# Activation transposes moved from TensorE and PSUM to DMA transposes on the SP queue, with a small staging ring and one shared state buffer

A Trainium2 kernel in raw Bass for eight cores, reviewed for correctness before it was run.

## The reference

~~~python
import jax, jax.numpy as jnp
from jax import lax
import numpy as np
D_MODEL = 1024
BATCH = 8
SEQ = 2048
DEPTH = 1
DEC_BATCH = 128
DEC_SEQ = 8
PAST_LEN = 16384
PAGE_SIZE = 128
MIX_WIDTH = D_MODEL
CONV_DIM = MIX_WIDTH // 2
CONV_GROUPS = 8
CONV_K = 3
HEADS_B = 8
HEAD_DIM_B = (MIX_WIDTH - CONV_DIM) // HEADS_B
CHUNK_DIM = HEADS_B * HEAD_DIM_B
CHUNK = 128
D_FF = ((8 * D_MODEL // 3 + 127) // 128) * 128
PLE_DIM = 256
IN_COLS = 3 * CONV_DIM + 2 * CHUNK_DIM
EPS = 1e-6
kernel_name = "hymba_conv_gmlp_macaron_step"
def rmsnorm(x, g):
    xf = x.astype(jnp.float32)
    y = xf * lax.rsqrt(jnp.mean(xf * xf, axis=-1, keepdims=True) + EPS)
    return (y * g.astype(jnp.float32)).astype(x.dtype)
def swiglu(x, w_gate, w_up, w_down):
    return (jax.nn.silu(x @ w_gate) * (x @ w_up)) @ w_down
def causal_dwconv(prev, z, w):
    L = z.shape[1]
    full = jnp.concatenate([prev, z], axis=1)
    y = sum(w[k] * full[:, k:k + L] for k in range(CONV_K))
    return y, full[:, full.shape[1] - (CONV_K - 1):]
def chunk_spatial_mix(v, w_s, b_s):
    B, L, H, D = v.shape
    n_chunks = -(-L // CHUNK)
    pad = n_chunks * CHUNK - L
    vp = jnp.pad(v, ((0, 0), (0, pad), (0, 0), (0, 0))).reshape(B, n_chunks, CHUNK, H, D)
    causal = jnp.tril(jnp.ones((CHUNK, CHUNK), dtype=bool))
    wm = jnp.where(causal[None], w_s, jnp.zeros_like(w_s))
    out = jnp.einsum('hts,bcshd->bcthd', wm, vp) + b_s.T[None, None, :, :, None]
    return out.reshape(B, n_chunks * CHUNK, H, D)[:, :L]
def layer(x, p_emb, conv_prev,
          ffn1_pre_g, ffn1_post_g, ffn1_w_gate, ffn1_w_up, ffn1_w_down,
          mix_pre_g, mix_post_g, w_in, conv_w, v_norm_g, w_s, b_s, out_g_a, out_g_b, w_out,
          ffn2_pre_g, ffn2_post_g, ffn2_w_gate, ffn2_w_up, ffn2_w_down,
          ple_w_gate, ple_w_proj, ple_post_g):
    B, L, _ = x.shape
    h = x + 0.5 * rmsnorm(swiglu(rmsnorm(x, ffn1_pre_g), ffn1_w_gate, ffn1_w_up, ffn1_w_down), ffn1_post_g)
    n = rmsnorm(h, mix_pre_g)
    proj = n @ w_in
    o = 0
    b_a = proj[..., o:o + CONV_DIM]; o += CONV_DIM
    c_a = proj[..., o:o + CONV_DIM]; o += CONV_DIM
    h_a = proj[..., o:o + CONV_DIM]; o += CONV_DIM
    u = proj[..., o:o + CHUNK_DIM]; o += CHUNK_DIM
    v = proj[..., o:o + CHUNK_DIM]
    conv_out, new_conv = causal_dwconv(conv_prev, c_a * h_a, conv_w)
    y_a = b_a * conv_out
    v_n = rmsnorm(v.reshape(B, L, HEADS_B, HEAD_DIM_B), v_norm_g)
    mixed = chunk_spatial_mix(v_n, w_s, b_s)
    y_b = (u.reshape(B, L, HEADS_B, HEAD_DIM_B) * mixed).reshape(B, L, CHUNK_DIM)
    n_cur = ((L - 1) % CHUNK) + 1
    v_cur = v_n[:, L - n_cur:]
    y = jnp.concatenate([rmsnorm(y_a, out_g_a), rmsnorm(y_b, out_g_b)], axis=-1) @ w_out
    h = h + rmsnorm(y, mix_post_g)
    h = h + 0.5 * rmsnorm(swiglu(rmsnorm(h, ffn2_pre_g), ffn2_w_gate, ffn2_w_up, ffn2_w_down), ffn2_post_g)
    gate = jax.nn.sigmoid(h @ ple_w_gate)
    h = h + rmsnorm(gate * (p_emb @ ple_w_proj), ple_post_g)
    return h, new_conv, v_cur
def setup_inputs(seed: int = 0) -> dict:
    key = jax.random.key(seed)
    ks = iter(jax.random.split(key, 40))
    f32 = jnp.float32
    def nrm(shape, scale):
        return jax.random.normal(next(ks), shape, f32) * scale
    def gain(shape):
        return 1.0 + 0.05 * jax.random.normal(next(ks), shape, f32)
    d = {}
    d["x_prompt"] = nrm((BATCH, SEQ, D_MODEL), 1.0)
    d["x_sample"] = nrm((DEC_BATCH, DEC_SEQ, D_MODEL), 1.0)
    d["p_prompt"] = nrm((DEPTH, BATCH, SEQ, PLE_DIM), 1.0)
    d["p_sample"] = nrm((DEPTH, DEC_BATCH, DEC_SEQ, PLE_DIM), 1.0)
    d["state_conv"] = nrm((DEPTH, DEC_BATCH, CONV_K - 1, CONV_DIM), 1.0)
    d["ffn1_pre_g"] = gain((DEPTH, D_MODEL))
    d["ffn1_post_g"] = gain((DEPTH, D_MODEL))
    d["ffn1_w_gate"] = nrm((DEPTH, D_MODEL, D_FF), D_MODEL ** -0.5)
    d["ffn1_w_up"] = nrm((DEPTH, D_MODEL, D_FF), D_MODEL ** -0.5)
    d["ffn1_w_down"] = nrm((DEPTH, D_FF, D_MODEL), D_FF ** -0.5)
    d["mix_pre_g"] = gain((DEPTH, D_MODEL))
    d["mix_post_g"] = gain((DEPTH, D_MODEL))
    d["w_in"] = nrm((DEPTH, D_MODEL, IN_COLS), D_MODEL ** -0.5)
    d["conv_w"] = nrm((DEPTH, CONV_K, CONV_DIM), CONV_K ** -0.5)
    d["v_norm_g"] = gain((DEPTH, HEADS_B, HEAD_DIM_B))
    d["w_s"] = nrm((DEPTH, HEADS_B, CHUNK, CHUNK), CHUNK ** -0.5)
    d["b_s"] = 1.0 + nrm((DEPTH, HEADS_B, CHUNK), 0.1)
    d["out_g_a"] = gain((DEPTH, CONV_DIM))
    d["out_g_b"] = gain((DEPTH, CHUNK_DIM))
    d["w_out"] = nrm((DEPTH, MIX_WIDTH, D_MODEL), MIX_WIDTH ** -0.5)
    d["ffn2_pre_g"] = gain((DEPTH, D_MODEL))
    d["ffn2_post_g"] = gain((DEPTH, D_MODEL))
    d["ffn2_w_gate"] = nrm((DEPTH, D_MODEL, D_FF), D_MODEL ** -0.5)
    d["ffn2_w_up"] = nrm((DEPTH, D_MODEL, D_FF), D_MODEL ** -0.5)
    d["ffn2_w_down"] = nrm((DEPTH, D_FF, D_MODEL), D_FF ** -0.5)
    d["ple_w_gate"] = nrm((DEPTH, D_MODEL, D_MODEL), D_MODEL ** -0.5)
    d["ple_w_proj"] = nrm((DEPTH, PLE_DIM, D_MODEL), PLE_DIM ** -0.5)
    d["ple_post_g"] = gain((DEPTH, D_MODEL))
    return d
def reference(x_prompt, x_sample, p_prompt, p_sample, state_conv,
              ffn1_pre_g, ffn1_post_g, ffn1_w_gate, ffn1_w_up, ffn1_w_down,
              mix_pre_g, mix_post_g, w_in, conv_w, v_norm_g, w_s, b_s, out_g_a, out_g_b, w_out,
              ffn2_pre_g, ffn2_post_g, ffn2_w_gate, ffn2_w_up, ffn2_w_down,
              ple_w_gate, ple_w_proj, ple_post_g):
    hp, hs = x_prompt, x_sample
    conv_p_list, conv_s_list, vp_list, vs_list = [], [], [], []
    for i in range(DEPTH):
        w = (ffn1_pre_g[i], ffn1_post_g[i], ffn1_w_gate[i], ffn1_w_up[i], ffn1_w_down[i],
             mix_pre_g[i], mix_post_g[i], w_in[i], conv_w[i], v_norm_g[i], w_s[i], b_s[i],
             out_g_a[i], out_g_b[i], w_out[i],
             ffn2_pre_g[i], ffn2_post_g[i], ffn2_w_gate[i], ffn2_w_up[i], ffn2_w_down[i],
             ple_w_gate[i], ple_w_proj[i], ple_post_g[i])
        zeros_prev = jnp.zeros((hp.shape[0], CONV_K - 1, CONV_DIM), hp.dtype)
        hp, conv_p, v_p = layer(hp, p_prompt[i], zeros_prev, *w)
        hs, conv_s, v_s = layer(hs, p_sample[i], state_conv[i].astype(hs.dtype), *w)
        conv_p_list.append(conv_p)
        conv_s_list.append(conv_s)
        vp_list.append(v_p)
        vs_list.append(v_s)
    new_conv_prompt = jnp.stack(conv_p_list)
    new_conv_sample = jnp.stack(conv_s_list)
    chunk_v_prompt = jnp.stack(vp_list)
    chunk_v_sample = jnp.stack(vs_list)
    return (hp, hs, new_conv_prompt, new_conv_sample, chunk_v_prompt, chunk_v_sample)
~~~

## The kernel before

This version passed the check below.

~~~python
import numpy as np
import concourse.bass as bass
import concourse.mybir as mybir
from concourse.bass_utils import run_bass_kernel_spmd
F32 = mybir.dt.float32
BF16 = mybir.dt.bfloat16
AF = mybir.ActivationFunctionType
ALU = mybir.AluOpType
AX = mybir.AxisListType
NCORES = 8
D = 1024
FF = 2816
NFF = 22
SEQ = 2048
NSAMP = 128
NTOK = SEQ + NSAMP
WMAX = 1152
PLE = 256
EPS = 1e-6
NSLOT = 8
SLOT_EL = 4096
NFILL = 44
BIGF = 13824
G1PRE, G1POST, GMPRE, GMPOST, G2PRE, G2POST, GPLE = range(7)
NGAIN = 7
CW, CGV, CGA, CGB = 0, 12, 16, 20
NGC = 24
_COLLECT = None
_USED = None
class Ev:
    __slots__ = ("sem", "val", "key", "idx")
    def __init__(self, sem, val, key, idx=None):
        self.sem, self.val, self.key, self.idx = sem, val, key, idx
def _flat(evs, out):
    for e in evs:
        if e is None:
            continue
        if isinstance(e, (list, tuple)):
            _flat(e, out)
        else:
            out.append(e)
    return out
class Eng:
    def __init__(self, nc, e, name):
        self.e, self.name = e, name
        self.sem = nc.alloc_semaphore("sem_" + name)
        self.n = 0
        self.idx = 0
        self.seen = {}
    def wait(self, *evs):
        best = {}
        for ev in _flat(evs, []):
            if ev.key not in best or best[ev.key].val < ev.val:
                best[ev.key] = ev
        for ev in best.values():
            if self.seen.get(ev.key, 0) >= ev.val:
                continue
            self.e.wait_ge(ev.sem, ev.val)
            self.seen[ev.key] = ev.val
            if _COLLECT is not None and ev.idx is not None:
                _COLLECT.add((ev.key, ev.idx))
    def mark(self, ins):
        self.idx += 1
        if _USED is not None and (self.name, self.idx) not in _USED:
            return Ev(self.sem, self.n, self.name, self.idx)
        self.n += 1
        ins.then_inc(self.sem, 1)
        return Ev(self.sem, self.n, self.name, self.idx)
class DmaSem:
    def __init__(self, nc, name):
        self.sem = nc.alloc_semaphore(name)
        self.name = name
        self.n = 0
    def add(self, ins):
        self.n += 16
        ins.then_inc(self.sem, 16)
        return Ev(self.sem, self.n, self.name)
class Bank:
    def __init__(self, ap):
        self.t = ap
        self.free = []
class Pass:
    def __init__(self, idx, rows, tiles, sample):
        self.idx, self.rows, self.tiles, self.sample = idx, rows, tiles, sample
        self.nb = len(rows)
    def blocks(self, ti):
        c0, w = self.tiles[ti]
        return list(range(c0 // 128, (c0 + w) // 128))
PASSES = [
    Pass(0, [128 * b for b in range(8)] + [SEQ], [(0, 384), (384, 384), (768, 384)], 8),
    Pass(1, [1024 + 128 * b for b in range(8)], [(0, 512), (512, 512)], None),
]
def build_program():
    nc = bass.Bass("TRN2", target_bir_lowering=False)
    def din(name, shape):
        return nc.dram_tensor(name, list(shape), F32, kind="ExternalInput").ap()
    def dout(name, shape):
        return nc.dram_tensor(name, list(shape), F32, kind="ExternalOutput").ap()
    x_d = din("x", [NTOK, D])
    pT_d = din("pT", [128, 2, NTOK])
    sc_d = din("sc", [128, 4, 32])
    gain_d = din("gain", [NGAIN, D])
    gcol_d = din("gcol", [128, NGC])
    gv_d = din("gv", [1, 512])
    w_d = din("w", [NFILL, 128, SLOT_EL])
    wsT_d = din("wsT", [128, 8, 128])
    wsS_d = din("wsS", [128, 8, 8])
    bs_d = din("bs", [2, 4, 128])
    y_d = dout("y", [NTOK, D])
    ncp_d = dout("ncp", [128, 8])
    ncs_d = dout("ncs", [128, 128])
    cvp_d = dout("cvp", [128, 512])
    cvs_d = dout("cvs", [128, 512])
    SP = Eng(nc, nc.sync, "sp")
    PE = Eng(nc, nc.tensor, "pe")
    ACT = Eng(nc, nc.scalar, "act")
    DVE = Eng(nc, nc.vector, "dve")
    POOL = Eng(nc, nc.gpsimd, "pool")
    h_t = nc.alloc_sbuf_tensor("h", [128, 9, D], F32)
    nT_t = nc.alloc_sbuf_tensor("nT", [128, 8, WMAX], BF16)
    big_t = nc.alloc_sbuf_tensor("big", [128, 2 * BIGF], BF16)
    ring_t = nc.alloc_sbuf_tensor("ring", [128, NSLOT, SLOT_EL], BF16)
    gain_t = nc.alloc_sbuf_tensor("gains", [128, 3, D], F32)
    zsc_t = nc.alloc_sbuf_tensor("zsc", [128, 2, D], F32)
    sg_t = nc.alloc_sbuf_tensor("sg", [128, 2, 512], F32)
    ident_t = nc.alloc_sbuf_tensor("ident", [128, 128], BF16)
    ones_t = nc.alloc_sbuf_tensor("ones", [128, 128], BF16)
    wmT_t = nc.alloc_sbuf_tensor("wmT", [128, 8, 128], BF16)
    wmTs_t = nc.alloc_sbuf_tensor("wmTs", [128, 8, 128], BF16)
    bbc_t = nc.alloc_sbuf_tensor("bbc", [128, 4, 128], F32)
    gc_t = nc.alloc_sbuf_tensor("gc", [128, NGC], F32)
    st_t = nc.alloc_sbuf_tensor("st", [128, 16, 4], F32)
    sv_t = nc.alloc_sbuf_tensor("sv", [128, 4, 3, 8], F32)
    carry_t = nc.alloc_sbuf_tensor("carry", [128, 4, 2], F32)
    sct_t = nc.alloc_sbuf_tensor("sct", [128, 4, 32], F32)
    ncv_t = nc.alloc_sbuf_tensor("ncv", [128, 4, 32], F32)
    bigf = big_t[:].bitcast(F32)
    hmid = big_t[:, 0:NFF * WMAX].rearrange("p (j s) -> p j s", j=NFF)
    ZR, YAB, MIXO = 0, 4608, 9216
    pT_v = bigf[:, 12672:12672 + 1152].bitcast(BF16).rearrange("p (k s) -> p k s", k=2)
    def nb(b, j0):
        return hmid[:, j0:j0 + 8, b * 128:(b + 1) * 128]
    def nbx(i):
        o = 8192 + 512 * (i % 8)
        return bigf[:, o:o + 512].bitcast(BF16).rearrange("p (k s) -> p k s", k=8)
    def gb(b):
        return zsc_t[:, 0, :] if b == 8 else bigf[:, 1024 * b:1024 * (b + 1)]
    ps = [nc.alloc_psum_tensor("ps%d" % i, [128, 1024], F32) for i in range(4)]
    banks = [Bank(ps[i // 2][:, 512 * (i % 2):512 * (i % 2) + 512]) for i in range(8)]
    rot = {"all": 0, "pair": 0, "tp": 0}
    def get_bank():
        b = banks[rot["all"] % 8]
        rot["all"] += 1
        assert b.free is not None
        PE.wait(b.free)
        b.free = None
        return b
    def get_tp():
        b = banks[6 + rot["tp"] % 2]
        rot["tp"] += 1
        assert b.free is not None
        PE.wait(b.free)
        b.free = None
        return b
    def get_pair():
        i = rot["pair"] % 3
        rot["pair"] += 1
        lo, hi = banks[2 * i], banks[2 * i + 1]
        assert lo.free is not None and hi.free is not None
        PE.wait(lo.free, hi.free)
        lo.free = hi.free = None
        return ps[i], lo, hi
    def mm_group(out_ap, pairs, wait=None):
        PE.wait(wait)
        n = len(pairs)
        ins = None
        for i, (l, r) in enumerate(pairs):
            ins = nc.tensor.matmul(out_ap, l, r, start=(i == 0), stop=(i == n - 1))
        return PE.mark(ins)
    def act(wait, **kw):
        ACT.wait(wait)
        return ACT.mark(nc.scalar.activation(**kw))
    def stt(wait, out, in0, scalar, in1, op0=ALU.mult, op1=ALU.mult):
        DVE.wait(wait)
        return DVE.mark(nc.vector.scalar_tensor_tensor(out=out, in0=in0, scalar=scalar, in1=in1, op0=op0, op1=op1))
    def tt(wait, out, in0, in1, op):
        DVE.wait(wait)
        return DVE.mark(nc.vector.tensor_tensor(out=out, in0=in0, in1=in1, op=op))
    def copy_v(wait, out, in_):
        DVE.wait(wait)
        return DVE.mark(nc.vector.tensor_copy(out, in_))
    slot_sem = [DmaSem(nc, "slot%d" % i) for i in range(NSLOT)]
    slot_rel = [None] * NSLOT
    fill_ev = {}
    wr = {"issued": 0, "used": 0}
    MAXFLY = 3
    FULL, HALF = SLOT_EL, SLOT_EL // 2
    FILL_W = [FULL] * 16 + [HALF] + [FULL] * 5 + [FULL] * 2 + [FULL] * 16 + [HALF] + [FULL] * 2 + [HALF]
    assert len(FILL_W) == NFILL
    def issue_next():
        f = wr["issued"]
        if f >= 2 * NFILL:
            return
        s = f % NSLOT
        POOL.wait(slot_rel[s], fill_ev.get(f - MAXFLY))
        ev = None
        for o in range(0, FILL_W[f % NFILL], HALF):
            ev = slot_sem[s].add(nc.gpsimd.dma_start(out=ring_t[:, s, o:o + HALF], in_=w_d[f % NFILL, :, o:o + HALF]))
        fill_ev[f] = ev
        wr["issued"] += 1
    def release(f, ev):
        slot_rel[f % NSLOT] = ev
        issue_next()
    def next_fill():
        f = wr["used"]
        wr["used"] += 1
        return f, fill_ev[f]
    def slot(f, kw, n):
        return ring_t[:, f % NSLOT, 0:kw * n].rearrange("p (k n) -> p k n", k=kw)
    gain_sem = [DmaSem(nc, "gain%d" % i) for i in range(3)]
    gain_ev = {}
    def gain_load(i, wait=None):
        if i >= 2 * NGAIN:
            return
        SP.wait(wait)
        gain_ev[i] = gain_sem[i % 3].add(nc.sync.dma_start(
            out=gain_t[:, i % 3, :], in_=gain_d[i % NGAIN:i % NGAIN + 1, :].broadcast_to([128, D])))
    def gain(i):
        return gain_t[:, i % 3, :]
    st_n = {"i": 0}
    def rstd_of(src, junk, wait, n, c=1.0):
        e = st_n["i"] % 16
        st_n["i"] += 1
        s = st_t[:, e, :]
        e1 = act(wait, out=junk, in_=src, func=AF.Square, accum_out=s[:, 0:1])
        e2 = act([e1], out=s[:, 1:2], in_=s[:, 0:1], func=AF.Ln, bias=c * EPS, scale=c / n)
        e3 = act([e2], out=s[:, 2:3], in_=s[:, 1:2], func=AF.Exp, scale=-0.5)
        return s[:, 2:3], e3
    tq = []
    nT_ev = {}
    def queue_T(b, src, wait):
        tq.append((b, src, wait))
    def emit_T(bank_of, on_act=True):
        b, src, wait = tq.pop(0)
        bank = bank_of()
        o = bank.t.bitcast(BF16).rearrange("p (k s) -> p k s", k=8)
        PE.wait(wait, ev_ident)
        ins = None
        for k in range(8):
            ins = nc.tensor.transpose(o[:, k, :], src[:, k, :], ident_t[:])
        ev = PE.mark(ins)
        dst = nT_t[:, :, b * 128:(b + 1) * 128]
        if on_act:
            e = act([ev], out=dst, in_=o, func=AF.Copy)
        else:
            e = copy_v([ev], dst, o)
        bank.free = e
        nT_ev[b] = e
        return ev
    h_ev = {}
    def pre(b, gi, dst, junk_wait=None):
        r, e3 = rstd_of(h_t[:, b, :], dst, [h_ev[b], junk_wait], D)
        e = stt([e3, gain_ev[gi]], dst, h_t[:, b, :].rearrange("p (k s) -> p k s", k=8), r,
                gain(gi).rearrange("p (k s) -> p k s", k=8))
        return e
    pc = {"ev": None}
    def pchain(ins):
        pc["ev"] = POOL.mark(ins)
        POOL.wait(pc["ev"])
        return pc["ev"]
    identf = bigf[:, 5952:6080]
    mask_v = bigf[:, 5696:5824]
    mbd_v = bigf[:, 5824:5952]
    pchain(nc.gpsimd.memset(identf, 0.0))
    ev_if = pchain(nc.gpsimd.affine_select(out=identf, in_=identf, compare_op=ALU.not_equal, fill=1.0, base=0,
                                           pattern=[[-1, 128]], channel_multiplier=1))
    for _ in range(3):
        issue_next()
    h_sem = [DmaSem(nc, "h%d" % b) for b in range(9)]
    def x_load(P, b, wait=None):
        SP.wait(wait)
        h_ev[b] = h_sem[b].add(nc.sync.dma_start(out=h_t[:, b, :], in_=x_d[P.rows[b]:P.rows[b] + 128, :]))
    x_load(PASSES[0], 0)
    gain_load(0)
    for b in range(1, 9):
        x_load(PASSES[0], b)
    c_sem = DmaSem(nc, "consts")
    wst_v = bigf[:, 4608:5632].rearrange("p (h s) -> p h s", h=8)
    wss_v = bigf[:, 5632:5696].rearrange("p (h s) -> p h s", h=8)
    c_sem.add(nc.sync.dma_start(out=gc_t[:], in_=gcol_d))
    c_sem.add(nc.sync.dma_start(out=wst_v, in_=wsT_d))
    c_sem.add(nc.sync.dma_start(out=wss_v, in_=wsS_d))
    c_sem.add(nc.sync.dma_start(out=sct_t[:], in_=sc_d))
    for hf in range(2):
        ev_c = c_sem.add(nc.sync.dma_start(out=bbc_t[64 * hf:64 * hf + 64, :, :],
                                           in_=bs_d[hf:hf + 1, :, :].broadcast_to([64, 4, 128])))
    gain_load(1)
    gain_load(2)
    ev_ident = copy_v([ev_if], ident_t[:], identf)
    pchain(nc.gpsimd.memset(ones_t[:], 1.0 / 512.0))
    pchain(nc.gpsimd.memset(mask_v, 1.0))
    pchain(nc.gpsimd.affine_select(out=mask_v, in_=mask_v, compare_op=ALU.is_ge, fill=0.0, base=0,
                                   pattern=[[1, 128]], channel_multiplier=-1))
    mbd3 = mbd_v.rearrange("p (q s) -> p q s", q=16)
    pchain(nc.gpsimd.memset(mbd_v, 1.0))
    pchain(nc.gpsimd.affine_select(out=mbd3, in_=mbd3, compare_op=ALU.is_ge, fill=0.0, base=0,
                                   pattern=[[-8, 16], [0, 8]], channel_multiplier=1))
    pchain(nc.gpsimd.affine_select(out=mbd3, in_=mbd3, compare_op=ALU.is_ge, fill=0.0, base=7,
                                   pattern=[[8, 16], [0, 8]], channel_multiplier=-1))
    pchain(nc.gpsimd.affine_select(out=mbd_v, in_=mbd_v, compare_op=ALU.is_ge, fill=0.0, base=0,
                                   pattern=[[1, 128]], channel_multiplier=-1))
    ev_pc = pchain(nc.gpsimd.memset(carry_t[:], 0.0))
    while wr["issued"] < NSLOT:
        issue_next()
    const = {}
    def late_consts():
        const["wm"] = tt([ev_pc, ev_c], wmT_t[:], wst_v, mask_v.unsqueeze(1).broadcast_to([128, 8, 128]), ALU.mult)
        const["wms"] = tt([ev_pc, ev_c], wmTs_t[:].rearrange("p h (q t) -> p h q t", q=16),
                          wss_v.unsqueeze(2).broadcast_to([128, 8, 16, 8]),
                          mbd3.unsqueeze(1).broadcast_to([128, 8, 16, 8]), ALU.mult)
    def gcol(i):
        return gc_t[:, i:i + 1]
    sg_free = [None, None]
    sgc = {"i": 0}
    hm = {"ev": None}
    def gu_unit(P, f, fev, j0, ti, guard):
        c0, w = P.tiles[ti]
        cols = slice(c0, c0 + w)
        sv = ring_t[:, f % NSLOT, :]
        wg = sv[:, 0:2048].rearrange("p (k n) -> p k n", k=8)
        wu = sv[:, 2048:4096].rearrange("p (k n) -> p k n", k=8)
        evl = None
        for jj in range(2):
            j = j0 + jj
            js = slice(jj * 128, (jj + 1) * 128)
            bg = get_bank()
            evg = mm_group(bg.t[:, 0:w], [(wg[:, k, js], nT_t[:, k, cols]) for k in range(8)],
                           wait=[fev, [nT_ev[b] for b in P.blocks(ti)]])
            bu = get_bank()
            evl = mm_group(bu.t[:, 0:w], [(wu[:, k, js], nT_t[:, k, cols]) for k in range(8)])
            si = sgc["i"] % 2
            sgc["i"] += 1
            ev_s = act([evg, sg_free[si]], out=sg_t[:, si, 0:w], in_=bg.t[:, 0:w], func=AF.Silu)
            bg.free = ev_s
            hm["ev"] = tt([ev_s, evl, guard(j)], hmid[:, j, cols], bu.t[:, 0:w], sg_t[:, si, 0:w], ALU.mult)
            bu.free = hm["ev"]
            sg_free[si] = hm["ev"]
        return evl
    def gu_stage(P, heads, guard, after_first=None):
        hd = [next_fill() for _ in range(heads)]
        evl = None
        nt = len(P.tiles)
        for ti in range(nt):
            while any(b not in nT_ev for b in P.blocks(ti)):
                emit_T(get_bank)
            for s, (f, fev) in enumerate(hd):
                if s == heads - 1 and ti + 1 < nt:
                    while tq and tq[0][0] in P.blocks(ti + 1):
                        emit_T(get_bank)
                evl = gu_unit(P, f, fev, 2 * s, ti, guard)
                if ti == 0 and s == 0 and after_first is not None:
                    after_first()
                if ti == nt - 1:
                    release(f, evl)
        assert not tq
        for s in range(heads, NFF // 2):
            f, fev = next_fill()
            for ti in range(nt):
                evl = gu_unit(P, f, fev, 2 * s, ti, guard)
            release(f, evl)
    zfree = [None, None]
    def post_stat(b, pair, ev, c, j0):
        pt, lo, hi = pair
        return rstd_of(pt[:].rearrange("p (k s) -> p k s", k=8), nb(b, j0), [ev], D, c)
    def post_apply(b, pair, st, gi):
        pt, lo, hi = pair
        zi = b % 2
        r, e3 = st
        e = stt([e3, gain_ev[gi], zfree[zi]], zsc_t[:, zi, :], pt[:], r, gain(gi))
        lo.free = hi.free = e
        h_ev[b] = zfree[zi] = tt([e], h_t[:, b, :], h_t[:, b, :], zsc_t[:, zi, :], ALU.add)
        return e
    def proj_block(P, b, nk, lhs, per, fl, wait, release_as_used):
        pair = get_pair()
        pt, lo, hi = pair
        PE.wait(wait)
        ins = None
        if release_as_used:
            for k in range(nk):
                f, fev = fl[k // per]
                PE.wait(fev)
                sv = slot(f, per, 1024) if (k // per) * per + per <= nk else slot(f, nk - (k // per) * per, 1024)
                for o, half in ((lo, 0), (hi, 1)):
                    ins = nc.tensor.matmul(o.t, lhs(k), sv[:, k % per, half * 512:half * 512 + 512],
                                           start=(k == 0), stop=(k == nk - 1))
                if k % per == per - 1 or k == nk - 1:
                    ev = PE.mark(ins)
                    release(f, ev)
            return pair, ev
        for o, half in ((lo, 0), (hi, 1)):
            for k in range(nk):
                f, fev = fl[k // per]
                PE.wait(fev)
                sv = ring_t[:, f % NSLOT, (k % per) * 1024 + half * 512:(k % per) * 1024 + half * 512 + 512]
                ins = nc.tensor.matmul(o.t, lhs(k), sv, start=(k == 0), stop=(k == nk - 1))
        return pair, PE.mark(ins)
    def tok_stage(P, nk, nfl, lhs, wait, gpost, c, lag, j0, pre_fn, hooks=None):
        fl = [next_fill() for _ in range(nfl)]
        pend = None
        for b in range(P.nb):
            last = b == P.nb - 1
            pair, ev = proj_block(P, b, nk, lambda k, b=b: lhs(b, k), 4, fl, wait(b), last)
            if hooks and b in hooks:
                hooks[b]()
            st = post_stat(b, pair, ev, c, j0)
            while tq and tq[0][0] <= b - lag:
                emit_T(get_tp)
            e = post_apply(b, pair, st, gpost)
            if lag == 1:
                pre_fn(b, ev)
            else:
                if pend is not None:
                    pre_fn(*pend)
                pend = (b, ev)
        if pend is not None:
            pre_fn(*pend)
        return e
    vo_sem = DmaSem(nc, "vo")
    gv_sem = DmaSem(nc, "gv")
    o_sem = DmaSem(nc, "small")
    cnt = {"sq": 0, "v": 0, "vn": 0}
    carry = {"ev": ev_pc}
    def mixer(P):
        nt = len(P.tiles)
        wm = max(w for _, w in P.tiles)
        zt = [bigf[:, ZR + i * 4 * (wm + 2):ZR + (i + 1) * 4 * (wm + 2)].rearrange("p (c s) -> p c s", c=4)
              for i in range(2)]
        zs = bigf[:, ZR + 3088:ZR + 3728].rearrange("p (c q s) -> p c q s", c=4, q=16)
        yab = bigf[:, YAB:YAB + 4 * WMAX].rearrange("p (c s) -> p c s", c=4)
        mixo = bigf[:, MIXO:MIXO + 4 * WMAX].rearrange("p (c s) -> p c s", c=4)
        vn = [bigf[:, ZR + 256 * i:ZR + 256 * (i + 1)].bitcast(BF16) for i in range(8)]
        sq = [bigf[:, ZR + 2048 + 256 * i:ZR + 2304 + 256 * i].bitcast(BF16) for i in range(4)]
        gvb = bigf[:, ZR + 3072:ZR + 3584]
        vout = bigf[:, ZR + 3584:ZR + 4096]
        sqv = [sg_t[:, i, :] for i in range(2)]
        fC, evC = next_fill()
        fH, evH = next_fill()
        def proj(f, fev, ti, c):
            c0, w = P.tiles[ti]
            b = get_bank()
            sv = slot(f, 8, 512)
            ev = mm_group(b.t[:, 0:w], [(sv[:, k, c * 128:(c + 1) * 128], nT_t[:, k, c0:c0 + w]) for k in range(8)],
                          wait=[fev, [nT_ev[x] for x in P.blocks(ti)]])
            return b, ev
        def parts(ti):
            c0, w = P.tiles[ti]
            smp = P.sample is not None and P.sample in P.blocks(ti)
            return c0, w, (w - 128 if smp else w), smp
        conv_ev = {}
        ev_zi = None
        e_carry = carry["ev"]
        evl = None
        for ti in range(nt):
            c0, w, wp, smp = parts(ti)
            z = zt[ti % 2]
            if ti == 0:
                ev_zi = copy_v([e_carry, ev_pc], z[:, :, 0:2], carry_t[:])
            if smp:
                ev_zs = copy_v([ev_c], zs[:, :, :, 0:2], sct_t[:].rearrange("p c (q s) -> p c q s", q=16))
            ca = []
            for c in range(4):
                b, evl = proj(fC, evC, ti, c)
                e = act([evl, conv_ev.get(ti - 2)], out=z[:, c, 2:2 + wp], in_=b.t[:, 0:wp], func=AF.Copy)
                if smp:
                    e = act(None, out=zs[:, c, :, 2:10], in_=b.t[:, wp:w].rearrange("p (q s) -> p q s", q=16),
                            func=AF.Copy)
                b.free = e
                ca.append(e)
            if ti == nt - 1:
                release(fC, evl)
            zev = []
            for c in range(4):
                b, evl = proj(fH, evH, ti, c)
                e = tt([evl, ca[c]], z[:, c, 2:2 + wp], b.t[:, 0:wp], z[:, c, 2:2 + wp], ALU.mult)
                if smp:
                    zv = zs[:, c, :, 2:10]
                    e = tt(None, zv, b.t[:, wp:w].rearrange("p (q s) -> p q s", q=16), zv, ALU.mult)
                b.free = e
                zev.append(e)
            if ti == nt - 1:
                release(fH, evl)
            if ti == 0:
                while tq:
                    ev_T = emit_T(get_bank)
            if ti + 1 < nt:
                ev_zi2 = copy_v([zev[3], conv_ev.get(ti - 1)], zt[(ti + 1) % 2][:, :, 0:2], z[:, :, wp:wp + 2])
            else:
                e_carry = copy_v([zev[3]], carry_t[:], z[:, :, wp:wp + 2])
            ce = []
            for c in range(4):
                e = act([zev[c], ev_zi, ev_T], out=yab[:, c, c0:c0 + wp], in_=z[:, c, 2:2 + wp], func=AF.Copy,
                        scale=gcol(CW + 8 + c))
                if smp:
                    e = act(None, out=yab[:, c, c0 + wp:c0 + w].rearrange("p (q s) -> p q s", q=16),
                            in_=zs[:, c, :, 2:10], func=AF.Copy, scale=gcol(CW + 8 + c))
                ce.append(e)
            for sh, kk in ((1, 1), (2, 0)):
                for c in range(4):
                    o = yab[:, c, c0:c0 + wp]
                    e = stt([ce[c], ev_zi], o, z[:, c, 2 - sh:2 - sh + wp], gcol(CW + kk * 4 + c), o,
                            ALU.mult, ALU.add)
                    if smp:
                        o = yab[:, c, c0 + wp:c0 + w].rearrange("p (q s) -> p q s", q=16)
                        e = stt([ev_zs], o, zs[:, c, :, 2 - sh:10 - sh], gcol(CW + kk * 4 + c), o, ALU.mult, ALU.add)
                    ce[c] = e
            conv_ev[ti] = ce
            if smp:
                e_ncv = copy_v([zev], ncv_t[:].rearrange("p c (q s) -> p c q s", q=16), zs[:, :, :, 8:10])
                SP.wait(e_ncv)
                o_sem.add(nc.sync.dma_start(out=ncs_d, in_=ncv_t[:].rearrange("p c s -> p (c s)")))
            if ti + 1 < nt:
                ev_zi = ev_zi2
        carry["ev"] = e_carry
        conv_all = [conv_ev[nt - 1], e_carry]
        if P.sample is not None:
            conv_all.append(e_ncv)
        if P.idx == 1:
            SP.wait(e_carry)
            o_sem.add(nc.sync.dma_start(out=ncp_d, in_=carry_t[:].rearrange("p c s -> p (c s)")))
        SP.wait(conv_all)
        ev_gv = gv_sem.add(nc.sync.dma_start(out=gvb, in_=gv_d.broadcast_to([128, 512])))
        fV, evV = next_fill()
        fB, evB = next_fill()
        fU, evU = next_fill()
        sq_free = [conv_all] * 4
        sqv_free = [None, None]
        vn_free = [None] * 8
        rs_free = zfree
        out_blk = P.sample if P.sample is not None else 7
        vo_ev = {"ev": None}
        y_ev = {}
        stat_pend = []
        norm_ev = {}
        def square(src, w, ev):
            i = cnt["sq"] % 4
            cnt["sq"] += 1
            e = act([ev, sq_free[i]], out=sq[i][:, 0:w], in_=src, func=AF.Square)
            return i, e
        def stat(sqs, w, bank_of=get_bank):
            bank = bank_of()
            for c, (i, e) in enumerate(sqs):
                PE.wait(e)
                ins = nc.tensor.matmul(bank.t[:, 0:w], ones_t[:], sq[i][:, 0:w], start=(c == 0), stop=(c == 3))
                sq_free[i] = PE.mark(ins)
            return bank, sq_free[i]
        def rstd_bc(bank, ev, dst, w, wait):
            e1 = act([ev, wait], out=dst[:, 0:w], in_=bank.t[:, 0:w], func=AF.Ln, bias=EPS, scale=1.0)
            bank.free = e1
            return act([e1], out=dst[:, 0:w], in_=dst[:, 0:w], func=AF.Exp, scale=-0.5)
        def vblock(b, vslots, prev):
            bank = get_bank()
            sv = slot(fV, 8, 512)
            ev = mm_group(bank.t, [(nT_t[:, k, b * 128:(b + 1) * 128], sv[:, k, :]) for k in range(8)],
                          wait=[evV, nT_ev[b]])
            i = cnt["v"] % 4
            qi = cnt["v"] % 2
            cnt["v"] += 1
            s = sv_t[:, i, :, :]
            e1 = act([ev, sqv_free[qi]], out=sqv[qi], in_=bank.t, func=AF.Square)
            DVE.wait(e1)
            e2 = DVE.mark(nc.vector.tensor_reduce(out=s[:, 0, :], in_=sqv[qi].rearrange("p (h d) -> p h d", h=8),
                                                  axis=AX.X, op=ALU.add))
            sqv_free[qi] = e2
            e3 = act([e2], out=s[:, 1, :], in_=s[:, 0, :], func=AF.Ln, bias=EPS, scale=1.0 / 64.0)
            e4 = act([e3], out=s[:, 2, :], in_=s[:, 1, :], func=AF.Exp, scale=-0.5)
            return b, bank, s, e4, ev
        def vfinish(b, bank, s, e4, ev):
            k = cnt["vn"] % 8
            cnt["vn"] += 1
            rb = s[:, 2, :].unsqueeze(2).broadcast_to([128, 8, 64])
            src = bank.t.rearrange("p (h d) -> p h d", h=8)
            e = tt([e4, vn_free[k], conv_all], vn[k].rearrange("p (h d) -> p h d", h=8), src, rb, ALU.mult)
            if b == out_blk:
                e5 = tt(None, vout.rearrange("p (h d) -> p h d", h=8), src, rb, ALU.mult)
                bank.free = e5
                e6 = tt([e5, ev_gv], vout, vout, gvb, ALU.mult)
                SP.wait(e6)
                vo_ev["ev"] = vo_sem.add(nc.sync.dma_start(out=cvs_d if P.sample is not None else cvp_d, in_=vout))
            else:
                bank.free = e
            return k, e
        def norm_tile(ti, bank_of=get_bank):
            c0, w = P.tiles[ti]
            par = ti % 2
            ra, rb = zsc_t[:, par, 0:512], zsc_t[:, par, 512:1024]
            ya, yb, ev_u = y_ev[ti]
            e_b = rstd_bc(*stat(yb, w, bank_of), rb, w, rs_free[par])
            e = None
            for c in range(8):
                src = yab[:, c, c0:c0 + w] if c < 4 else mixo[:, c - 4, c0:c0 + w]
                e = stt([ya if c < 4 else e_b, ev_u], nT_t[:, c, c0:c0 + w], src, gcol(CGA + c if c < 4 else CGB + c - 4),
                        (ra if c < 4 else rb)[:, 0:w])
            rs_free[par] = e
            for b in P.blocks(ti):
                norm_ev[b] = e
        for ti in range(nt):
            c0, w, wp, smp = parts(ti)
            blks = P.blocks(ti)
            vs = []
            prev = None
            for b in blks:
                cur = vblock(b, vs, prev)
                if prev is not None:
                    vs.append(vfinish(*prev))
                prev = cur
            vs.append(vfinish(*prev))
            if ti == nt - 1:
                release(fV, prev[4])
            if ti >= 1:
                norm_tile(ti - 1)
            sqa = []
            for c in range(4):
                b, evl = proj(fB, evB, ti, c)
                y = yab[:, c, c0:c0 + w]
                e = tt([evl], y, b.t[:, 0:w], y, ALU.mult)
                b.free = e
                sqa.append(square(y, w, e))
            if ti == nt - 1:
                release(fB, evl)
            for c in range(4):
                bank = get_bank()
                ins = None
                for i, b in enumerate(blks):
                    k, e = vs[i]
                    PE.wait(e, const["wms"] if b == P.sample else const["wm"])
                    wmx = wmTs_t if b == P.sample else wmT_t
                    for half in range(2):
                        hh = 2 * c + half
                        ins = nc.tensor.matmul(bank.t[64 * half:64 * half + 64, i * 128:(i + 1) * 128],
                                               vn[k][:, hh * 64:(hh + 1) * 64], wmx[:, hh, :], start=True, stop=True)
                evm = PE.mark(ins)
                npb = wp // 128
                e = stt([evm, ev_c], mixo[:, c, c0:c0 + wp].rearrange("p (n s) -> p n s", n=npb),
                        bank.t[:, 0:wp].rearrange("p (n s) -> p n s", n=npb), gcol(CGV + c),
                        bbc_t[:, c, :].unsqueeze(1).broadcast_to([128, npb, 128]), ALU.mult, ALU.add)
                if smp:
                    e = stt(None, mixo[:, c, c0 + wp:c0 + w].rearrange("p (q s) -> p q s", q=16),
                            bank.t[:, wp:w].rearrange("p (q s) -> p q s", q=16), gcol(CGV + c),
                            bbc_t[:, c, 0:8].unsqueeze(1).broadcast_to([128, 16, 8]), ALU.mult, ALU.add)
                bank.free = e
                mix_e = e
            for k, _ in vs:
                vn_free[k] = evm
            e_a = rstd_bc(*stat(sqa, w), zsc_t[:, ti % 2, 0:512], w, rs_free[ti % 2])
            sqb = []
            for c in range(4):
                b, evl = proj(fU, evU, ti, c)
                y = mixo[:, c, c0:c0 + w]
                e = tt([evl, mix_e], y, b.t[:, 0:w], y, ALU.mult)
                b.free = e
                sqb.append(square(y, w, e))
            y_ev[ti] = (e_a, sqb, evl)
        release(fU, evl)
        def tail():
            norm_tile(nt - 1, get_tp)
        return norm_ev, tail, vo_ev["ev"]
    pt_sem = DmaSem(nc, "pT")
    y_sem = [DmaSem(nc, "y%d" % b) for b in range(9)]
    out_ev = {}
    def ple(P, N, base, pT_ev, groups):
        fg = [next_fill() for _ in range(2)]
        fp, evp = next_fill()
        nxt = {"x": [], "stt": None}
        def xchain(blks):
            for b in blks:
                if N is not None and b < N.nb:
                    e = pre(b, base + NGAIN, nbx(b))
                    queue_T(b, nbx(b), e)
        prevg = []
        for gi, grp in enumerate(groups):
            lastg = gi == len(groups) - 1
            sig = {}
            for b in grp:
                while tq and b not in nT_ev:
                    emit_T(get_tp)
                pair, ev = proj_block(P, b, 8, lambda k, b=b: nT_t[:, k, b * 128:(b + 1) * 128], 4, fg, [nT_ev[b]],
                                      lastg and b == grp[-1])
                pt, lo, hi = pair
                e = act([ev, gb_guard(b)], out=gb(b), in_=pt[:], func=AF.Sigmoid)
                lo.free = hi.free = e
                sig[b] = e
                if gi == 0 and b == grp[-1]:
                    while tq:
                        emit_T(get_tp)
                del nT_ev[b]
            if N is not None:
                while tq:
                    emit_T(get_tp, on_act=False)
            zev = {}
            for b in grp:
                pair = get_pair()
                pt, lo, hi = pair
                PE.wait(evp, pT_ev)
                ins = None
                for o, half in ((lo, 0), (hi, 1)):
                    for k in range(2):
                        sv = ring_t[:, fp % NSLOT, k * 1024 + half * 512:k * 1024 + half * 512 + 512]
                        ins = nc.tensor.matmul(o.t, pT_v[:, k, b * 128:(b + 1) * 128], sv, start=(k == 0), stop=(k == 1))
                ev = PE.mark(ins)
                zev[b] = tt([ev, sig[b]], gb(b), pt[:], gb(b), ALU.mult)
                lo.free = hi.free = zev[b]
                if lastg and b == grp[-1]:
                    release(fp, ev)
            xchain(prevg)
            st = {}
            for b in grp:
                st[b] = rstd_of(gb(b), sg_t[:].rearrange("p a s -> p (a s)"), [zev[b]], D)
            for b in grp:
                r, e3 = st[b]
                e = stt([e3, gain_ev[base + GPLE]], gb(b), gb(b), r, gain(base + GPLE))
                nxt["stt"] = e
                e = tt([e], gb(b), gb(b), h_t[:, b, :], ALU.add)
                SP.wait(e)
                out_ev[b] = y_sem[b].add(nc.sync.dma_start(out=y_d[P.rows[b]:P.rows[b] + 128, :], in_=gb(b)))
                if N is not None and b < N.nb:
                    x_load(N, b, [e])
            prevg = grp
        gain_load(base + GPLE + 3, [nxt["stt"]])
        xchain(prevg)
    guards = {"gb8": None}
    def gb_guard(b):
        return guards["gb8"] if b == 8 else None
    x_T = {}
    def first_norms(blks):
        for b in blks:
            e = pre(b, 0, nbx(b), x_T.get(b - 8))
            queue_T(b, nbx(b), e)
    first_norms(range(3))
    for b in range(3):
        x_T[b] = emit_T(get_bank, on_act=False)
    first_norms(range(3, 6))
    def rest_of_start():
        first_norms(range(6, 9))
        late_consts()
    for P in PASSES:
        base = P.idx * NGAIN
        N = PASSES[P.idx + 1] if P.idx == 0 else None
        def guard1(j, P=P):
            if P.idx == 0:
                return None
            lo, hi = j * 576 // 1024, (j * 576 + 575) // 1024
            return [out_ev.get(x) for x in range(lo, hi + 1) if x < 8]
        def guard_none(j):
            return None
        gu_stage(P, 2 if P.idx == 0 else 4, guard1, rest_of_start if P.idx == 0 else None)
        hm1 = hm["ev"]
        gain_load(base + GMPOST, [hm1])
        def pre_mid(gi, j0):
            def f(b, ev_d):
                e = pre(b, gi, nb(b, j0), ev_d)
                queue_T(b, nb(b, j0), e)
                last_pre["ev"] = e
            return f
        last_pre = {"ev": None}
        nT_ev.clear()
        tok_stage(P, NFF, 6, lambda b, k: hmid[:, k, b * 128:(b + 1) * 128], lambda b: [hm["ev"]],
                  base + G1POST, 4.0, 1, 14, pre_mid(base + GMPRE, 14))
        gain_load(base + G2PRE, [last_pre["ev"]])
        gain_load(base + G2POST, [last_pre["ev"]])
        norm_ev, tail, vo_last = mixer(P)
        ACT.wait(vo_last)
        nT_ev.clear()
        tok_stage(P, 8, 2, lambda b, k: nT_t[:, k, b * 128:(b + 1) * 128], lambda b: [norm_ev[b]],
                  base + GMPOST, 1.0, 3, 0, pre_mid(base + G2PRE, 0), {0: tail})
        gain_load(base + GPLE, [last_pre["ev"]])
        gain_load(base + NGAIN, [last_pre["ev"]])
        POOL.wait(vo_last, last_pre["ev"])
        w = P.tiles[-1][0] + P.tiles[-1][1]
        pT_ev = None
        for i, r0 in enumerate(sorted(set([P.rows[0]] + ([P.rows[8]] if P.nb == 9 else [])))):
            n = 1024 if i == 0 else 128
            pT_ev = pt_sem.add(nc.gpsimd.dma_start(out=pT_v[:, :, i * 1024:i * 1024 + n], in_=pT_d[:, :, r0:r0 + n]))
        gu_stage(P, 3, guard_none, None)
        def cast(b, ev_d):
            e = copy_v([h_ev[b], ev_d], nb(b, 14), h_t[:, b, :].rearrange("p (k s) -> p k s", k=8))
            queue_T(b, nb(b, 14), e)
        nT_ev.clear()
        tok_stage(P, NFF, 6, lambda b, k: hmid[:, k, b * 128:(b + 1) * 128], lambda b: [hm["ev"]],
                  base + G2POST, 4.0, 1, 14, cast)
        gain_load(base + NGAIN + 1, [h_ev[P.nb - 1]])
        guards["gb8"] = h_ev[P.nb - 1]
        groups = [[0, 1, 2], [3, 4, 5], [6, 7, 8]] if P.nb == 9 else [[0, 1, 2], [3, 4, 5], [6], [7]]
        ple(P, N, base, pT_ev, groups)
        if P.nb == 9:
            zfree[0] = out_ev[8]
    for ds in [o_sem, vo_sem] + y_sem:
        SP.wait(Ev(ds.sem, ds.n, ds.name))
    assert wr["used"] == 2 * NFILL and wr["issued"] == 2 * NFILL
    return nc
def build_two_pass():
    global _COLLECT, _USED
    _COLLECT, _USED = set(), None
    build_program()
    _USED, _COLLECT = _COLLECT, None
    try:
        return build_program()
    finally:
        _USED = None
_CACHE = {}
def kernel(**inputs):
    f32 = np.float32
    g = lambda k: np.asarray(inputs[k], dtype=f32)
    xp, xsm = g("x_prompt"), g("x_sample")
    pp, psm = g("p_prompt")[0], g("p_sample")[0]
    scv = g("state_conv")[0]
    def cols(v, n):
        return v.reshape(n, 128).T
    gcol = np.concatenate([cols(g("conv_w")[0], 12), cols(g("v_norm_g")[0], 4), cols(g("out_g_a")[0], 4),
                           cols(g("out_g_b")[0], 4)], axis=1)
    gain = np.stack([g("ffn1_pre_g")[0], g("ffn1_post_g")[0], g("mix_pre_g")[0], g("mix_post_g")[0],
                     g("ffn2_pre_g")[0], g("ffn2_post_g")[0], g("ple_post_g")[0]])
    W = np.zeros((NFILL, 128, SLOT_EL), f32)
    def kp(w):
        return w.reshape(w.shape[0] // 128, 128, w.shape[1]).transpose(1, 0, 2)
    def put(f, a):
        W[f, :, 0:a.shape[1] * a.shape[2]] = a.reshape(128, -1)
    def put_gu(f, wg, wu):
        a, b = kp(wg), kp(wu)
        for s in range(11):
            W[f + s, :, 0:2048] = a[:, :, s * 256:(s + 1) * 256].reshape(128, 2048)
            W[f + s, :, 2048:4096] = b[:, :, s * 256:(s + 1) * 256].reshape(128, 2048)
    def put_k4(f, w):
        a = kp(w)
        for s in range(0, a.shape[1], 4):
            put(f + s // 4, a[:, s:s + 4, :])
    put_gu(0, g("ffn1_w_gate")[0], g("ffn1_w_up")[0])
    put_k4(11, g("ffn1_w_down")[0])
    win = kp(g("w_in")[0])
    for i, blk in enumerate([1, 2, 4, 0, 3]):
        put(17 + i, win[:, :, blk * 512:(blk + 1) * 512])
    put_k4(22, g("w_out")[0])
    put_gu(24, g("ffn2_w_gate")[0], g("ffn2_w_up")[0])
    put_k4(35, g("ffn2_w_down")[0])
    put_k4(41, g("ple_w_gate")[0])
    put(43, kp(g("ple_w_proj")[0]))
    ws = g("w_s")[0]
    shared = {
        "gain": gain, "gcol": gcol, "gv": g("v_norm_g")[0].reshape(1, 512), "w": W,
        "wsT": ws.transpose(2, 0, 1),
        "wsS": np.tile(ws[:, 0:8, 0:8].transpose(2, 0, 1), (16, 1, 1)),
        "bs": g("b_s")[0].reshape(4, 2, 128).transpose(1, 0, 2),
    }
    shared = {k: np.ascontiguousarray(v, dtype=f32) for k, v in shared.items()}
    in_maps = []
    for c in range(NCORES):
        m = dict(shared)
        m["x"] = np.ascontiguousarray(np.concatenate([xp[c], xsm[16 * c:16 * c + 16].reshape(128, D)], axis=0))
        p = np.concatenate([pp[c], psm[16 * c:16 * c + 16].reshape(128, PLE)], axis=0)
        m["pT"] = np.ascontiguousarray(p.T.reshape(2, 128, NTOK).transpose(1, 0, 2))
        s = scv[16 * c:16 * c + 16].reshape(16, 2, 4, 128)
        m["sc"] = np.ascontiguousarray(s.transpose(3, 2, 0, 1).reshape(128, 4, 32))
        in_maps.append(m)
    if "nc" not in _CACHE:
        _CACHE["nc"] = build_two_pass()
    res = run_bass_kernel_spmd(_CACHE["nc"], in_maps, core_ids=list(range(NCORES)))
    R = res.results
    y_prompt = np.stack([np.asarray(R[c]["y"])[:SEQ] for c in range(NCORES)]).astype(f32)
    y_sample = np.concatenate([np.asarray(R[c]["y"])[SEQ:].reshape(16, 8, D) for c in range(NCORES)]).astype(f32)
    ncp = np.stack([np.asarray(R[c]["ncp"]).reshape(128, 4, 2).transpose(2, 1, 0).reshape(2, 512)
                    for c in range(NCORES)])[None].astype(f32)
    ncs = np.concatenate([np.asarray(R[c]["ncs"]).reshape(128, 4, 16, 2).transpose(2, 3, 1, 0).reshape(16, 2, 512)
                          for c in range(NCORES)])[None].astype(f32)
    cvp = np.stack([np.asarray(R[c]["cvp"]).reshape(128, 8, 64) for c in range(NCORES)])[None].astype(f32)
    cvs = np.concatenate([np.asarray(R[c]["cvs"]).reshape(16, 8, 8, 64) for c in range(NCORES)])[None].astype(f32)
    return (y_prompt, y_sample, ncp, ncs, cvp, cvs)
~~~

## The change

The change takes the eight 128x128 transposes per token block off TensorE, along with their PSUM banks and evacuation copies. Each block's eight become one DMA transpose issued from SP straight into `nT_t`. Normalised blocks are staged contiguously in a two-slot ring `nbr_t`, whose reuse is guarded by the completion event of the transpose that read the slot. Four rotating semaphores track the transposes, and `ncv_t` shares storage with `sct_t` to make room for the ring.

~~~diff
--- before.py
+++ after.py
@@ -132,15 +132,22 @@
     st_t = nc.alloc_sbuf_tensor("st", [128, 16, 4], F32)
     sv_t = nc.alloc_sbuf_tensor("sv", [128, 4, 3, 8], F32)
     carry_t = nc.alloc_sbuf_tensor("carry", [128, 4, 2], F32)
     sct_t = nc.alloc_sbuf_tensor("sct", [128, 4, 32], F32)
-    ncv_t = nc.alloc_sbuf_tensor("ncv", [128, 4, 32], F32)
+    ncv_t = sct_t
     bigf = big_t[:].bitcast(F32)
     hmid = big_t[:, 0:NFF * WMAX].rearrange("p (j s) -> p j s", j=NFF)
     ZR, YAB, MIXO = 0, 4608, 9216
     pT_v = bigf[:, 12672:12672 + 1152].bitcast(BF16).rearrange("p (k s) -> p k s", k=2)
     def nb(b, j0):
         return hmid[:, j0:j0 + 8, b * 128:(b + 1) * 128]
+    nbr_t = nc.alloc_sbuf_tensor("nbr", [128, 2, 8, 128], BF16)
+    nbr_ev = [None, None]
+    nbr_n = {"i": 0}
+    def nbr():
+        i = nbr_n["i"] % 2
+        nbr_n["i"] += 1
+        return i, nbr_t[:, i, :, :]
     def nbx(i):
         o = 8192 + 512 * (i % 8)
         return bigf[:, o:o + 512].bitcast(BF16).rearrange("p (k s) -> p k s", k=8)
     def gb(b):
@@ -237,27 +244,23 @@
         e3 = act([e2], out=s[:, 2:3], in_=s[:, 1:2], func=AF.Exp, scale=-0.5)
         return s[:, 2:3], e3
     tq = []
     nT_ev = {}
-    def queue_T(b, src, wait):
-        tq.append((b, src, wait))
+    def queue_T(b, src, wait, ri=None):
+        tq.append((b, src, wait, ri))
+    t_sem = [DmaSem(nc, "t%d" % i) for i in range(4)]
+    t_n = {"i": 0}
     def emit_T(bank_of, on_act=True):
-        b, src, wait = tq.pop(0)
-        bank = bank_of()
-        o = bank.t.bitcast(BF16).rearrange("p (k s) -> p k s", k=8)
-        PE.wait(wait, ev_ident)
-        ins = None
-        for k in range(8):
-            ins = nc.tensor.transpose(o[:, k, :], src[:, k, :], ident_t[:])
-        ev = PE.mark(ins)
-        dst = nT_t[:, :, b * 128:(b + 1) * 128]
-        if on_act:
-            e = act([ev], out=dst, in_=o, func=AF.Copy)
-        else:
-            e = copy_v([ev], dst, o)
-        bank.free = e
+        b, src, wait, ri = tq.pop(0)
+        SP.wait(wait)
+        i = t_n["i"] % 4
+        t_n["i"] += 1
+        e = t_sem[i].add(nc.sync.dma_start(out=nT_t[:, :, b * 128:(b + 1) * 128],
+                                           in_=src, transpose=True))
         nT_ev[b] = e
-        return ev
+        if ri is not None:
+            nbr_ev[ri] = e
+        return e
     h_ev = {}
     def pre(b, gi, dst, junk_wait=None):
         r, e3 = rstd_of(h_t[:, b, :], dst, [h_ev[b], junk_wait], D)
         e = stt([e3, gain_ev[gi]], dst, h_t[:, b, :].rearrange("p (k s) -> p k s", k=8), r,
@@ -514,9 +517,9 @@
                         e = stt([ev_zs], o, zs[:, c, :, 2 - sh:10 - sh], gcol(CW + kk * 4 + c), o, ALU.mult, ALU.add)
                     ce[c] = e
             conv_ev[ti] = ce
             if smp:
-                e_ncv = copy_v([zev], ncv_t[:].rearrange("p c (q s) -> p c q s", q=16), zs[:, :, :, 8:10])
+                e_ncv = copy_v([zev, ev_zs], ncv_t[:].rearrange("p c (q s) -> p c q s", q=16), zs[:, :, :, 8:10])
                 SP.wait(e_ncv)
                 o_sem.add(nc.sync.dma_start(out=ncs_d, in_=ncv_t[:].rearrange("p c s -> p (c s)")))
             if ti + 1 < nt:
                 ev_zi = ev_zi2
@@ -756,10 +759,11 @@
         hm1 = hm["ev"]
         gain_load(base + GMPOST, [hm1])
         def pre_mid(gi, j0):
             def f(b, ev_d):
-                e = pre(b, gi, nb(b, j0), ev_d)
-                queue_T(b, nb(b, j0), e)
+                ri, dst = nbr()
+                e = pre(b, gi, dst, [ev_d, nbr_ev[ri]])
+                queue_T(b, dst, e, ri)
                 last_pre["ev"] = e
             return f
         last_pre = {"ev": None}
         nT_ev.clear()
@@ -781,10 +785,11 @@
             n = 1024 if i == 0 else 128
             pT_ev = pt_sem.add(nc.gpsimd.dma_start(out=pT_v[:, :, i * 1024:i * 1024 + n], in_=pT_d[:, :, r0:r0 + n]))
         gu_stage(P, 3, guard_none, None)
         def cast(b, ev_d):
-            e = copy_v([h_ev[b], ev_d], nb(b, 14), h_t[:, b, :].rearrange("p (k s) -> p k s", k=8))
-            queue_T(b, nb(b, 14), e)
+            ri, dst = nbr()
+            e = copy_v([h_ev[b], ev_d, nbr_ev[ri]], dst, h_t[:, b, :].rearrange("p (k s) -> p k s", k=8))
+            queue_T(b, dst, e, ri)
         nT_ev.clear()
         tok_stage(P, NFF, 6, lambda b, k: hmid[:, k, b * 128:(b + 1) * 128], lambda b: [hm["ev"]],
                   base + G2POST, 4.0, 1, 14, cast)
         gain_load(base + NGAIN + 1, [h_ev[P.nb - 1]])
~~~

## The check

The check is the build for the chip, then a run in the instruction-level simulator with its race detector on. The run must end, and the outputs must be finite and agree with the reference within bounds. The ways it can end:

A. it passes
B. a data race: two accesses to the same memory (SBUF, PSUM or DRAM) that nothing orders, a PSUM bank conflict among them
C. a semaphore race: a wait that different increments can meet, or an increment or clear that is not ordered with a wait and can change what the wait sees
D. deadlock or hang: instructions wait on each other for ever, whether the build finds the cycle, the simulator stops, or the run times out
E. NaN or inf turns up in an output or on the way
F. wrong values: finite, but they differ from the reference by more than the check allows
G. a read of memory that was never written or still holds another tile's data, or an access out of bounds
H. the build refuses the kernel: no space, an operand or instruction that the hardware rules do not allow, or a check of the builder such as low-precision accumulation
I. the chip stops the program with an error

## The review, before the run

**SBUF space.** The old allocations sum to 209152 bytes per partition. The ring adds 4096 and the alias returns 512, giving 212736. The Trainium skill's page "SBUF — State Buffer" puts usable space at about 208 KiB, or 212992. It fits, with little to spare.

**The alias.** `sct_t` is read by `ev_zs` and overwritten by `e_ncv`, which now waits on `[zev, ev_zs]`. Only pass 0 has the sample block. Safe.

**Transpose shapes.** The source is a contiguous bf16 `[128, 8, 128]`. The destination has 256-byte rows at 32-byte-aligned starts. Swapping the outer dimensions gives the layout the matmuls want. Builder support for a 3-D SBUF-to-SBUF form is not proved by the code. Only SP issues transposes, so there is one stream.

**Overwriting `nT_t`.** TensorE program order used to protect its readers. Now only `SP.wait(wait)` does.
- In the token stages, `wait` descends from the same block's `proj_block` event through ACT and DVE, so earlier matmuls have finished.
- In `ple`, the chain runs through sigmoid, the output add, `x_load` and `pre`. Safe.

**Startup sources.** Block 8 reuses `nbx(0)` and waits on `x_T[0]`, now a DMA event. The `hmid` writes over that region follow TensorE waits on all nine transposes.

**Deadlock and PSUM.** Every wait names an event earlier in trace order. Dropping `get_bank`/`get_tp` from `emit_T` only shifts the rotation. Both safe.

**Semaphores `t_sem`.** `i = t_n["i"] % 4` gives startup transposes 0 to 8 the semaphores 0,1,2,3,0,1,2,3,0.
- TensorE's first `gu_unit` waits for `t_sem[0] >= 16`, meaning transpose 0.
- Transpose 4 also adds 16 to `t_sem[0]`. Its SP issue waits only for block 4's `pre`, which depends on the x load, the gain and ACT/DVE order.
- Nothing makes transpose 4 wait for transpose 0 to complete, or for TensorE's wait to pass. Eight increments from each would satisfy the wait with block 0 half written.
- The same holds for transposes 1 and 5, and 2 and 6. It recurs in `xchain`, where next-pass blocks 0 and 4 share a semaphore.

The Trainium skill's page "DMA: Bandwidth & Descriptors" describes this hazard when two in-flight DMAs share a semaphore, and says queue order does not order completion. The old kernel avoided it everywhere: `h_sem` and `y_sem` are per block, while `slot_sem` and `c_sem` are waited on only at their totals. Stages using `nbr` are safe, since transpose n's source waits on transpose n-2, or on n-4 for the last block of the lag 3 stage.

**The ring `nbr_t`.** The guard `nbr_ev[ri]` is set in `emit_T`, so block n-2 must already be emitted when block n's `pre` is traced.
- With lag 1 this holds.
- With lag 3 (`w_out`), iteration b emits blocks up to b-3 and then runs `pre(b-1)`, which uses the slot of b-3. This just holds.
- After the loop, `pre_fn(*pend)` runs `pre(nb-1)`. The last iteration emitted only up to nb-4, so block nb-3 is still in `tq` and its slot is overwritten under a stale guard.

With nb = 9, block 8 overwrites block 6. With nb = 8, block 7 overwrites block 5. The next SP work is `gain_load(base + GPLE, [last_pre["ev"]])`, so SP waits for the overwrite before issuing the queued transpose. No data race results: block 6 deterministically receives block 8's normalised data and FFN2 is computed for the wrong tokens. That is far outside tolerance if the run reaches comparison.

**Numerics.** Casts and formulas are unchanged.

**Least trust.** The startup reuse of `t_sem[0]` deserves least. It is reached early in the run and the race detector should see it before outputs are compared. The ring overwrite is a second, independent fault. If the detector treats transfers on one SP queue as ordered, wrong values are what would surface.

Chances: A 0.01, B 0.06, C 0.48, D 0.02, E 0.01, F 0.30, G 0.02, H 0.09, I 0.01

Forecast: C

## The result

The version failed with a semaphore race.

~~~text
SemaphoreRace: PE (I-162) waits for semaphore $116 t0 >= 16, which can be met by SP (I-132) (incremented it to 16) and also by SP (I-239) (incremented it to 32): on hardware the wait may pass after either.
~~~

## Why

**The fault.** `t_sem = [DmaSem(nc, "t%d" % i) for i in range(4)]` and `i = t_n["i"] % 4` give every fourth transpose the same semaphore. At startup no line makes transpose 4 wait until transpose 0 has landed or its waiters have passed.

**Counting it out.** `DmaSem.add` raises the running total by 16, so t0 reaches 16 at its first use and 32 at its second. These are transposes 0 and 4. `tq` is first in, first out, and the opening norms queue blocks in order, so they carry blocks 0 and 4. SP (I-132) is therefore block 0's transpose and SP (I-239) is block 4's.

The first wait by TensorE on t0 is in the first matmul group of the first `gu_unit`: `wait=[fev, [nT_ev[b] for b in P.blocks(ti)]]`. Tile 0 of pass 0 is 384 columns, so blocks 0, 1 and 2, and `nT_ev[0]` is t0 at 16. Nothing gives TensorE an earlier one, since `emit_T` no longer touches PE. That is PE (I-162).

**Why nothing orders the two.** Block 0 is transposed before `gu_stage` is entered. Block 4 is transposed inside it, after the first unit, by the loop `while tq and tq[0][0] in P.blocks(ti + 1)`. That is later in code order, but on another engine. SP's only wait there is `SP.wait(wait)`, the DVE event of block 4's `pre`. That event depends on the x load, the gain load and ACT and DVE order, and on no TensorE instruction or completion of transpose 0. Eight increments from each transfer already make 16.

The same holds for transposes 1 and 5, and for 3 and 7: block 7's `pre` waits for nothing in tile 1, where TensorE first waits for block 3. It does not hold for 2 and 6. Block 6's `pre` is traced after the first unit, so on ACT it follows a `Silu` that waited for matmuls issued after TensorE's wait on t2. The tool named only the first pair.

**Why the old version passed.** Transposes were TensorE instructions there, and `nT_ev[b]` was the event of the ACT or DVE copy. Those marks come from an in-order engine counter, so each value is reached by one known instruction. The kernel's per-block DMA semaphores, `h_sem` and `y_sem`, show the safe pattern.

**Smallest repair (not run).** Allocate nine semaphores and set `i = b`. Two transposes of one block are far apart: the later one's source follows through TensorE work that waited for the earlier one. That removes the ambiguous count and does more than silence the check. The SBUF alias, `ev_zs` and the `nbr_t` ring have nothing to do with this message.

**A second fault, by reading.** In the `lag` 3 stage the last iteration emits blocks up to `nb-4`. Then `pre_fn(*pend)` prepares block `nb-1` in the ring slot of block `nb-3`, which is still in `tq`. Its guard `nbr_ev[ri]` is the event of block `nb-5`. With nine blocks, block 8 overwrites block 6. Next, `gain_load(base + GPLE, [last_pre["ev"]])` makes SP wait for that write before it issues block 6's transpose, so the wrong data is read in a fixed order.

A fix would emit `tq` up to block `nb-3` before the final `pre_fn`, not run. A third slot costs 2048 bytes, and by the count of allocations far fewer remain.

**Not settled.** The run stopped at the race, so it does not show the ring fault in the outputs. Nor does it show whether the three-dimensional `transpose=True` transfer yields the layout the matmuls expect.

## On a chip

It can do harm on a chip: TensorE may pass its wait on a mixture of increments and read columns of `nT_t` for block 0 that have not landed. This rests on the Trainium skill's page "DMA: Bandwidth & Descriptors", which reports stale reads on trn2 when two transfers in flight shared a semaphore. How often the timing would line up in this kernel is not shown.

## The review in hindsight

The forecast was C and the result is C. The deciding step was writing out the rotation, "0,1,2,3,0,1,2,3,0", and then asking what block 4's issue on SP waits for: "Nothing makes transpose 4 wait for transpose 0 to complete, or for TensorE's wait to pass." The tool names the same semaphore, value, waiter and pair of increments. The review's list of further pairs was not exact: 2 and 6 are ordered through ACT, and 3 and 7 are missing from it.

The comparison with `h_sem` and `y_sem` was useful, because it showed that the old kernel kept its per-block loads and stores on separate semaphores.

The review also ranked the two faults correctly: the startup race is met early, while the `nbr_t` overwrite would show only when outputs are compared. That overwrite follows from the code but no run shown reached it, so the 0.30 given to F was never put to the test.

## What to carry to other kernels

When work moves from an in-order engine to DMA, the counter that ordered its completions is lost, and each wait must be checked again. For every DMA semaphore in a rotation, list the transfers that share it and find the line that makes the later one wait for the earlier one to land. If no such line exists, give each transfer in flight its own semaphore or wait only for the total of all of them; issuing both from one queue does not order their completion.
